# Transformer layer step with stick-breaking and dilated attention over prompt and samples

A Trainium2 kernel in raw Bass, and a series of changes to it. Each change is traced through the code, then its result is given.

Each engine runs its own instruction stream, and counted semaphores such as `copied`, `probable`, `turned` and `summed` order every access that crosses streams. `attention` alternates a stick-breaking phase ("sb") and a dilated phase ("dl") for four head pairs; each phase has `NS` = 40 slots and treats 16 score rows kept in `work`. The vector engine copies scores from PSUM into a row, and the scalar engine applies `Exp` in `soften`. For dilated rows the vector engine inverts the sum in `running_sum` and the scalar engine scales the row in `normalise`; for stick-breaking rows a reversed scan, a subtraction and a second `Exp` follow. The tensor engine waits for `probable` before it turns the rows for the value products, while projections, gating, sample tokens and the output stage are interleaved with or follow these phases.

## The inputs

The reference program's inputs, by name, type and shape:

~~~text
x_prompt: float32 [1, 1024, 1024]
x_sample: float32 [8, 8, 1024]
cache_k_sb: float32 [1, 20, 128, 8, 64]
cache_v_sb: float32 [1, 20, 128, 8, 64]
cache_k_dil: float32 [1, 8, 256, 8, 64]
cache_v_dil: float32 [1, 8, 256, 8, 64]
page_table: int32 [8, 2]
pre_norm_w: float32 [1, 1024]
w_in: float32 [1, 1024, 4096]
sb_bias: float32 [1, 8]
sb_norm_w: float32 [1, 512]
dil_norm_w: float32 [1, 512]
w_out: float32 [1, 1024, 1024]
post_norm_w: float32 [1, 1024]
~~~

## The kernel

This version passes the check below. Parts that the changes do not touch are left out, as marked.

~~~python
import concourse.bass as bass
from concourse import mybir
from contextlib import ExitStack
F32 = mybir.dt.float32
F32R = mybir.dt.float32r
I32 = mybir.dt.int32
ACT = mybir.ActivationFunctionType
ALU = mybir.AluOpType
AX = mybir.AxisListType
P = 128
D = 1024
NK = D // P
HD = 64
NPAIR = 4
SEQ = 1024
NSAMP = 64
DB, DS = 8, 8
TOK = SEQ + NSAMP
NBLK = SEQ // P
EPS = 1e-6
SCALE = HD ** -0.5
FAR = 1e30
LINEAR = 40.0
EXP_LN_SET = 6
CHUNKS = [(0, 384, 384), (384, 384, 384), (768, 256, 320)]
TILE = {"K": 0, "Q": 1, "V": 2, "G": 3}
TILE_COL = {"Q": 0, "K": 512, "V": 1024, "G": 1536}
KINDS = list(TILE)
def _units(order):
    return [(g, k) for g in order for k in range(NK if g[0] in TILE else 1)]
UNITS = _units([("K", 0), ("K", 1), ("TK", 0), ("K", 2), ("Q", 0), ("Q", 1), ("Q", 2), ("V", 0), ("V", 1), ("TV", 0),
# ... lines 32 to 34 left out
UNITS_FIRST = [u for u in UNITS if u[0][0] != "M"]
FIRST_V = UNITS_FIRST.index((("V", 0), 0))
UNITS_LATE = [u for u in UNITS if u[0][0] != "G"]
UNITS_GATE = [u for u in UNITS if u[0][0] == "G"]
LAST_AT = {2: (("M", 0), 0), 6: (("M", 1), 0)}
def last_units(s):
    return UNITS_GATE[2 * s:2 * s + 2] + ([LAST_AT[s]] if s in LAST_AT else [])
def _order(units, small):
    out = []
    for u in units:
        if u and (u[0][0] not in TILE) == small and u[0] not in out:
            out.append(u[0])
    return out
BIG = _order(UNITS, False)
SMALL = _order(UNITS, True)
SMALL_FIRST = _order(UNITS_FIRST, True)
NBIG, NSMALL = len(BIG), len(SMALL)
PAIRS = (6, 7, 5, 4, 3, 2, 1, 0)
ROWS = [(h, n) for n in PAIRS for h in range(2)]
PIECES = [(n, c) for n in PAIRS for c in range(n // 4 + 1)]
NPIECES = 2 * len(PIECES)
STEPS = [(h, g, c) for g in (3, 2, 1, 0) for h in range(2) for c in range(g + 1)]
NROWS, NSTEPS = len(ROWS), len(STEPS)
STEP_END = {(h, g): STEPS.index((h, g, g)) + 1 for h in range(2) for g in range(4)}
FOLD_OF = [(0, 1), (1, 1), (0, 0), (1, 0)]
FOLD_END = [STEP_END[(h, 2 * c)] for h, c in FOLD_OF]
ROW_OFF = {}
# ... lines 62 to 65 left out
WORK_LEN = _at
ROW_OFF[0, 4] = ROW_OFF[0, 6]
FREE_AT = {(h, n): (-1, STEP_END[(h, n // 2)]) for h, n in ROWS}
FREE_AT[0, 4] = (0, STEP_END[(0, 3)])
FREE_AT[0, 6] = (-1, STEP_END[(0, 2)])
K_LOADS, V_LOADS = (16, 8), (17, 9)
TOKENS = [4, 5, 6, 7, 0, 1, 2, 3]
NS = 2 * NSTEPS
HIGH_AT = {14 + 2 * e: e for e in range(8)}
PIECE_SLOT = [-15, -12, -9, -6, 2, 5, 8, 11, 14, 17, 20, 22]
LEAD_FROM = NS + PIECE_SLOT[0]
ROW_SLOT = [PIECE_SLOT[PIECES.index((n, n // 4))] + 2 * h for h, n in ROWS]
def pieces_at(s):
    return [(off, p) for off in (0, 1) for p, at in enumerate(PIECE_SLOT) if at == s - NS * off]
def rows_at(s, lag):
    return [(off, r) for off in (0, 1) for r, at in enumerate(ROW_SLOT) if at + lag == s - NS * off]
def piece_columns(p):
    n, c = PIECES[p]
    return min(512, P * (n + 1) - 512 * c)
def step_columns(k):
    _, g, c = STEPS[k]
    return 512 if c < g else 384
def unit_cost(u):
    if u is None:
        return 0.5
    (kind, j), _ = u
    if kind in TILE:
        return 3 * CHUNKS[j][2]
    return 2048 if kind == "M" else 800
# ... lines 95 to 118 left out
SHARE = {"first": shares(UNITS_FIRST[FIRST_V:], True), "main": shares(UNITS, False), "late": shares(UNITS_LATE, False, 1.2), "last": [last_units(s) for s in range(NS)]}
def finished(units):
    return [u[0] for u in units if u and (u[0][0] not in TILE or u[1] == NK - 1)]
ENDED = {name: [finished(units) for units in share] for name, share in SHARE.items()}
FIRST = finished(UNITS_FIRST[:FIRST_V])
ENDED["first"][LEAD_FROM - 1] = [("Q", 2)]
def turn_order(name):
    out = [("T" + k, j) for k in "K" for j in range(3)] if name == "first" else []
    for s in range(NS):
        if name != "first" and s % 2 == 0:
            out.append(("T", s // 2))
        out += [u[0] for u in SHARE[name][s] if u and u[0][0] not in TILE]
    return out
TURNS = {name: turn_order(name) for name in SHARE}
def big_no(ph, group):
    return NBIG * ph + BIG.index(group)
def small_no(ph, group):
    if isinstance(ph, int) and ph == 0:
        return SMALL_FIRST.index(group)
    if isinstance(ph, int) and ph >= 8:
        return NSMALL * 8 - 2 + 2 * (ph - 8) + group[1]
    return NSMALL * ph - 2 + SMALL.index(group)
def before(x, n):
    return isinstance(x, int) and x < n
def hymba_step(nc, x_prompt, x_sample, cache_k_sb, cache_v_sb, cache_k_dil, cache_v_dil, page_table,
# ... lines 144 to 147 left out
    with stack:
        main = ExitStack()
        def sb(name, shape, dt=F32, ctx=stack):
            return ctx.enter_context(nc.sbuf_tensor(name, shape, dt))
        def sem(name):
            return stack.enter_context(nc.semaphore(name))
# ... lines 154 to 225 left out
        ps = [stack.enter_context(nc.psum_tensor(n, s, F32)) for n, s in
# ... lines 227 to 321 left out
        def hold(eng, name):
            eng.sem_inc(held[name], 1)
        def row_tile(r):
            h, n = ROWS[r]
            return work[:, ROW_OFF[h, n]:ROW_OFF[h, n] + P * (n + 1)]
        def turn_bank(name, item):
            return sc_bank[:, 2 + TURNS[name].index(item) % 2, :]
        def phase_of(kind, i):
            return 2 * i + (1 if kind == "sb" else 2)
        def projections(kind, i, units, units_before):
            ph = phase_of(kind, i)
            if kind == "sb":
                return (ph, 1, i, units), (ph - 1, 0, i, units_before)
            return (ph, 0, i + 1, units), (ph - 1, 1, i, units_before)
        def ended_at(now, then, s, lag):
            t = s - lag
            if t >= 0 and now[3] == "last" and ENDED["last"][t] and ENDED["last"][t][0][0] == "G":
                return then[0:3] + (("last", ENDED["last"][t]),)
            if t >= 0:
                return now[0:3] + ((now[3], ENDED[now[3]][t]),)
            return then[0:3] + ((then[3], ENDED[then[3]][t + NS]),)
        def row_of(kind, i, off):
            if off == 0:
                return kind, i
            return ("dl", i) if kind == "sb" else ("sb", i + 1)
        def chunk_of(ph, j):
            c = 1 - j
            return slice(512 * c, 512 * c + 512)
        def mix(br, i):
            return bass.ds(i + 4 * br, 1) if not isinstance(i, int) else slice(i + 4 * br, i + 4 * br + 1)
# ... lines 352 to 354 left out
            def load_tile(ph, br, i, kind):
                for h in range(2):
                    n = 4 * ph + TILE[kind]
                    if not (isinstance(n, int) and n < 1):
                        sp.wait_ge(w_set, 2 * n - 1 + h)
                        hold(sp, "sp")
                    col = i * P + (4 * 512 * br + TILE_COL[kind])
                    sp.dma_start(w_raw[:, h], w_view[:, 4 * h:4 * h + 4, bass.ds(col, P)]).then_inc(w_loaded[h], 16)
# ... lines 363 to 378 left out
            def keep(ph, br, i, j):
                c = 1 - j
                sp.wait_ge(gated_set, 2 * (ph - 1) + j + 1)
                hold(sp, "sp")
                dst = mixed[bass.ds(i + 4 * br, 1), :, 4 * c:4 * c + 4, :].rearrange("e p t c -> (e p) t c")
                sp.dma_start(dst, gated[:, br, chunk_of(ph, j)].rearrange("p (t c) -> p t c", t=4)).then_inc(y_kept, 16)
# ... lines 385 to 412 left out
            def body(i, last):
                projection_traffic(2 * i + 1, 1, i, None if last else (0, i + 1))
                if not last:
                    projection_traffic(2 * i + 2, 0, i + 1, (1, i + 1))
# ... lines 417 to 422 left out
            def load_wo(e):
                sp.dma_start(wo_raw[:, e, :], wo_view[:, e, :]).then_inc(wo_in[e], 16)
            def load_paged(i, kv):
                cols = slice(i * P, i * P + P)
                for n in range(16):
                    src = pool_rows[kv][bass.ds(page_of[n], 1), :, cols].rearrange("a p c -> (a p) c")
                    sp.dma_start((kc0, vc0)[kv][:, n, :], src).then_inc((k_in, v_in)[kv][0], 16)
            def load_windows(i, kv):
                cols = slice(i * P, i * P + P)
                for b in range(DB):
                    src = win_rows[kv][b, :, cols].rearrange("(g p) c -> p g c", p=P)
                    sp.dma_start((kc1, vc1)[kv][:, 2 * b:2 * b + 2, :], src).then_inc((k_in, v_in)[kv][1], 16)
            def load_new(i, br):
                sp.dma_start(v_new[:, br, :], rows_s[br][1][:, :, i * P:i * P + P]).then_inc(v_in[br], 16)
            def load_terms(i):
                sp.dma_start(s_table[:], c_sample_table[i:i + 1].rearrange("a p x n -> (a p) x n")).then_inc(s_table_in, 16)
# ... lines 439 to 456 left out
            def residual_in(n):
                t, b = TOKENS[n], n % 2
                sp.dma_start(x_out[:, b], xp[t * P:t * P + P, :]).then_inc(x2_in[b], 16)
            def output_rows(n):
                t, b = TOKENS[n], n % 2
                sp.wait_ge(out_sum, n + 1)
                sp.dma_start(yp[t * P:t * P + P, :], m_out[:, b]).then_inc(y_out[b], 16)
            def load_y(n):
                t, b = TOKENS[n], n % 2
                if n >= 2:
                    sp.wait_ge(yh_set, n - 1)
                    sp.wait_ge(yl_set, n - 1)
                sp.dma_start(y_in[:, b], mixed[0:7, :, t, :].rearrange("e p c -> p e c")).then_inc(y_loaded[b], 16)
# ... lines 470 to 512 left out
        def _(pe):
# ... lines 514 to 616 left out
            def turn_rows(ph, k, name, before_name):
                h, g, c = STEPS[k]
                if c == 0:
                    pe.wait_ge(probable, NROWS * (ph - 1) + max(ROWS.index((h, 2 * g)), ROWS.index((h, 2 * g + 1))) + 1)
                bank_free(ph, name, before_name, TURNS[name].index(("T", k)))
                bank = turn_bank(name, ("T", k))
# ... lines 623 to 647 left out
            def turn_group(j, g, bank):
                for n in range(4 * g, 4 * g + 4):
                    last = mm(bank[:, (n % 4) * P:(n % 4) * P + P], kcs[j % 2][:, n, :], ident, start=True,
                              stop=True, is_transpose=True)
                last.then_inc(kct_turned, 1)
# ... lines 653 to 680 left out
            def sample_turn(j, back):
                pe.wait_ge(s_dve, 5 * j + (4 if back else 1))
                for x in range(3):
                    last = mm(proj_bank[:, 0 if back else 1, x * P:x * P + P], (es if back else zs)[:, x, :], ident,
                              start=True, stop=True, is_transpose=True)
                last.then_inc(s_pe, 1)
# ... lines 687 to 722 left out
            attention("sb", NPAIR - 1, "late", "main")
            attention("dl", NPAIR - 1, "last", "late", lead=False)
            def output(b, first, end):
                for n in range(first, end):
# ... lines 727 to 732 left out
            def start_output(n):
                pe.wait_ge(yl_set, n + 1)
                if n >= 2:
                    pe.wait_ge(out_norm, n - 1)
# ... lines 737 to 770 left out
        def _(act):
# ... lines 772 to 774 left out
            def evacuate(ph, br, i, groups):
                name, groups = groups
                for kind, j in groups:
# ... lines 778 to 780 left out
                    if kind == "M":
# ... lines 782 to 784 left out
                        act.wait_ge(rooted, 4 * (ph - 1) + 2 * j + 1)
                        av(mean_t[:], mean_t[:], ACT.Exp, scale=-0.5).then_inc(rooted, 1)
                        continue
                    if kind in TILE:
                        act.wait_ge(big_done, big_no(ph, (kind, j)) + 1)
                        src = proj_bank[:, BIG.index((kind, j)) % 2, :]
                    if kind == "K":
                        av(k_hi[br][:, c0:c0 + n_p], src[:, 0:n_p], ACT.Copy).then_inc(hi_set, 1)
                    elif kind == "Q":
                        av(q_hi[br][:, c0:c0 + n_p], src[:, 0:n_p], ACT.Copy,
                           scale=(SCALE if br == 0 else -SCALE)).then_inc(hi_set, 1)
                    elif kind == "G":
                        n = 3 * ph + j
# ... lines 798 to 801 left out
                    else:
# ... lines 803 to 807 left out
                        nb = n_p // P
                        ins = av(stage[:, m % 2, 0:nb, :].rearrange("p b c -> p (b c)"), src[:, 0:n_p], ACT.Copy)
                        if j == 2:
                            ins = av(stage[0:NSAMP, m % 2, 2, :], src[0:NSAMP, 2 * P:3 * P], ACT.Copy)
                        ins.then_inc(stage_v, 1)
                        b0 = c0 // P
                        av(v_st[br][:, b0:b0 + nb, 0:4:3, :], src[:, 0:n_p].rearrange("p (b h d) -> p b h d", b=nb, h=2),
                           ACT.Copy).then_inc(hi_set, 1)
            def follow(ph, br, i, groups):
                for kind, j in groups[1]:
                    if kind == "G":
                        n, n_p = 3 * ph + j, CHUNKS[j][1]
                        act.wait_ge(gate_act, 3 * n + 2)
                        av(turn[:, j % 2, 0:n_p], turn[:, j % 2, 0:n_p], ACT.Exp, scale=-1.0).then_inc(gate_act, 1)
            def fold(ph, which):
                h, c = FOLD_OF[which]
                own, other = slice(HD * h, HD * h + HD), slice(HD * (1 - h), HD * (1 - h) + HD)
                act.wait_ge(summed, NSTEPS * (ph - 1) + FOLD_END[which])
                act.wait_ge(gated_set, 2 * (ph - 1) + (1 - c) + 1)
                av(head_t[own, 512 * c:512 * c + 512], o_bank[other, which % 2, :], ACT.Copy).then_inc(fold_hi, 1)
            def load_table(h, head):
                act.dma_start(tables[:, h], c_prompt_table[bass.ds(head, 1)].rearrange("a p n -> (a p) n")).then_inc(table_in[h], 16)
            def copy_window(i, b, kv):
                src = win_rows[kv][bass.ds(2 * i + b, 1)]
                act.dma_start(win_out[kv][bass.ds(2 * i + b, 1), 0:win, :], src).then_inc(rows_out, 16)
            def token_stats(t):
# ... lines 834 to 837 left out
                if t >= 1:
                    act.wait_ge(x_sum, 3 * t)
                av(junk[0:rows, :], x_in[t][0:rows], ACT.Square, accum_out=small[0:rows, c:c + 1]).then_inc(x_sum, 1)
                act.wait_ge(x_sum, 3 * t + 1)
                av(small[0:rows, c + 1:c + 2], small[0:rows, c:c + 1], ACT.Ln, scale=1.0 / D,
                   bias=eps_c[0:rows, 0:1]).then_inc(x_sum, 1)
                act.wait_ge(x_sum, 3 * t + 2)
                av(small[0:rows, c + 2:c + 3], small[0:rows, c + 1:c + 2], ACT.Exp, scale=-0.5).then_inc(x_sum, 1)
            act.wait_ge(consts_set, 1)
            token_stats(0)
            token_stats(1)
            for t in range(9):
                rows = P if t < 8 else NSAMP
                if t + 2 < 9:
                    token_stats(t + 2)
                for half in range(2):
                    n = 2 * t + half
                    act.wait_ge(x_turned, n + 1)
                    av(h_hi[:, 4 * half:4 * half + 4, t * P:t * P + rows],
                       sc_bank[:, n % 3, :].rearrange("p (b n) -> p b n", b=4)[:, :, 0:rows], ACT.Copy).then_inc(hh_set, 1)
                if t in (5, 8):
                    evacuate(0, 0, 0, ("first", [("K", t // 3 - 1)]))
            for group in FIRST[2:]:
                evacuate(0, 0, 0, ("first", [group]))
            def high_part(a, k, name):
                n = step_columns(k)
                act.wait_ge(turned, NSTEPS * a + k + 1)
                if not (before(a, 1) and k < 2):
                    act.wait_ge(summed, NSTEPS * a + k - 1)
                av(a_hi[:, k % 2, 0:n], turn_bank(name, ("T", k))[:, 0:n], ACT.Copy).then_inc(high_set, 1)
            def soften(kind, i, r):
                row, n = row_tile(r), P * (ROWS[r][1] + 1)
                h, m = ROWS[r]
                act.wait_ge(copied, NPIECES * (phase_of(kind, i) - 1) + 2 * PIECES.index((m, m // 4)) + h + 1)
                if kind == "dl":
                    if r >= 4:
                        act.wait_ge(probable, NROWS * (phase_of(kind, i) - 1) + r - 3)
                    av(row, row, ACT.Exp, scale=-1.0, bias=small[:, 4 + r % 4:5 + r % 4],
                       accum_out=small[:, 8 + r % 4:9 + r % 4]).then_inc(dl_exp, 1)
                    return
                tmp = sums[:, r % 2, 0:n]
                if not (before(i, 1) and r < 2):
                    act.wait_ge(sb_diff, NROWS * i + r - 1)
                av(tmp, row, ACT.Exp).then_inc(sb_exp, 1)
                act.wait_ge(sb_exp, NROWS * i + r + 1)
                av(tmp, tmp, ACT.Ln, bias=one_c[:, 0:1]).then_inc(sb_ln, 1)
            def normalise(i, r):
                act.wait_ge(dl_rec, NROWS * i + r + 1)
                av(row_tile(r), row_tile(r), ACT.Copy, scale=small[:, 8 + r % 4:9 + r % 4]).then_inc(probable, 1)
            def probability(i, r):
                act.wait_ge(sb_diff, NROWS * i + r + 1)
                av(row_tile(r), row_tile(r), ACT.Exp).then_inc(probable, 1)
            def copy_keys(n, bank):
                g = n % 4
                act.wait_ge(kct_turned, n + 1)
                av(kct[:, 4 * g:4 * g + 4, :].rearrange("p n c -> p (n c)"), bank, ACT.Copy).then_inc(kct_set, 1)
            def sample_soften(j):
                act.wait_ge(s_dve, 5 * j + 1)
                av(es[:], es[:], ACT.Exp).then_inc(s_act, 1)
                act.wait_ge(s_act, 3 * j + 1)
                av(es[:], es[:], ACT.Ln, bias=one_c[:, 0:1]).then_inc(s_act, 1)
            def sample_weights(j):
                act.wait_ge(s_dve, 5 * j + 4)
                av(us[:], us[:], ACT.Exp).then_inc(s_act, 1)
            def sample_exp(j):
                act.wait_ge(s_dve, 5 * j + 2)
                av(es[:].rearrange("p x n -> p (x n)"), proj_bank[:, 1, 0:384], ACT.Exp, scale=-1.0,
                   bias=small[:, 22:23], accum_out=small[:, 23:24]).then_inc(s_act, 1)
            def sample_copy(j):
                act.wait_ge(s_pe, 4 * j + 3)
                av(us[:].rearrange("p x n -> p (x n)"), proj_bank[:, 0, 0:384], ACT.Copy).then_inc(s_act, 2)
            def high(n, src=None):
                if n >= 2:
                    act.wait_ge(out_done, n - 1)
                if src is None:
                    act.wait_ge(y_loaded[n % 2], 16 * (n // 2 + 1))
                    av(y_hi[:, n % 2, 0:7], y_in[:, n % 2], ACT.Copy)
                    act.wait_ge(gated_set, 17 if n < 4 else 18)
                    av(y_hi[:, n % 2, 7], gated[:, 1, TOKENS[n] * P:TOKENS[n] * P + P], ACT.Copy).then_inc(yh_set, 1)
                    return
                av(y_hi[:, n % 2], src, ACT.Copy).then_inc(yh_set, 1)
            def output_weight(e):
                act.wait_ge(wo_in[e], 16)
                av(wo_hi[:, e, :], wo_raw[:, e, :], ACT.Copy).then_inc(wo_hi_set, 1)
            def attention(kind, i, units, units_before, first=0, last=False):
                ph = phase_of(kind, i)
                now, then = projections(kind, i, units, units_before)
                for s in range(first, NS):
                    if first == 0 and s % 2 == 0:
                        high_part(ph - 1, s // 2, units)
                    for off, r in rows_at(s, 1):
                        if not (last if off else first):
                            soften(*row_of(kind, i, off), r)
                    follow(*ended_at(now, then, s, 1))
                    evacuate(*ended_at(now, then, s, 0))
                    for off, r in rows_at(s, 4):
                        k_, i_ = row_of(kind, i, off)
                        if k_ == "sb" and not (last if off else first):
                            probability(i_, r)
                    for off, r in rows_at(s, 3):
                        k_, i_ = row_of(kind, i, off)
                        if k_ == "dl" and not (last if off else first):
                            normalise(i_, r)
                    if units_before is not None and not (kind == "sb" and before(i, 1)) and s == 0:
                        fold(ph - 1, 3)
                    for f in range(3):
                        if first == 0 and s == 2 * FOLD_END[f] + 1:
                            fold(ph, f)
                    if last and s in HIGH_AT:
                        if HIGH_AT[s] == 0:
                            act.wait_ge(big_done, NBIG * 8)
                        output_weight(HIGH_AT[s])
                    if last and s in (29, 32):
                        for g in (0, 1) if s == 29 else (2, 3):
                            copy_keys(g, proj_bank[:, g % 2, :])
                    if last and s == 35:
                        evacuate(2 * NPAIR + 1, 0, 0, (None, [("M", 0)]))
                    if last and s == 38:
                        high(0)
                    if first == 0 and s in (12, 32):
                        copy_window(i, 0 if kind == "sb" else 1, 0 if s == 12 else 1)
                    if kind == "dl" and first == 0 and not last and s == 26:
                        load_table(0, 2 * i + 2)
                        load_table(1, 2 * i + 3)
                if last:
                    fold(ph, 3)
            load_table(0, 0)
            load_table(1, 1)
            attention("dl", -1, "first", None, first=LEAD_FROM)
            attention("sb", 0, "main", "first")
            attention("dl", 0, "main", "main")
            with act.Fori(1, NPAIR - 1) as i:
                attention("sb", i, "main", "main")
                attention("dl", i, "main", "main")
            attention("sb", NPAIR - 1, "late", "main")
            attention("dl", NPAIR - 1, "last", "late", last=True)
            def output_norm(n):
                b = n % 2
                act.wait_ge(out_done, n + 1)
                if n >= 2:
                    act.wait_ge(y_out[b], (n - b) * 8)
                c = 12 + 4 * b
                bank = sc_bank[:, 2 * b:2 * b + 2, :].rearrange("p a n -> p (a n)")
                av(m_out[:, b], bank, ACT.Square, accum_out=small[:, c:c + 1]).then_inc(out_root, 1)
                act.wait_ge(out_root, 3 * n + 1)
                av(small[:, c + 1:c + 2], small[:, c:c + 1], ACT.Ln, scale=1.0 / D, bias=eps_c[:, 0:1]).then_inc(out_root, 1)
                act.wait_ge(out_root, 3 * n + 2)
                av(small[:, c + 2:c + 3], small[:, c + 1:c + 2], ACT.Exp, scale=-0.5).then_inc(out_root, 1)
            def keys_turned(j):
                for g in range(4):
                    copy_keys(4 * j + g, proj_bank[:, g % 2, :])
            def sample_tile(n):
# ... lines 990 to 1002 left out
                if j == 7:
# ... lines 1004 to 1007 left out
                    act.wait_ge(s_gate, 4)
                    av(g_all[:], g_all[:], ACT.Exp, scale=-1.0).then_inc(s_gate, 1)
                    act.wait_ge(s_root, 2)
                    t = t_all[:].rearrange("p e n -> p (e n)")
                    av(t, o_bank[:, 1, :], ACT.Ln, bias=eps_c[:, 0:1]).then_inc(s_root, 1)
                    act.wait_ge(s_root, 3)
                    av(t, t, ACT.Exp, scale=-0.5).then_inc(s_root, 1)
                else:
                    keys_turned(j + 1)
# ... lines 1017 to 1023 left out
        def _(dve):
            ve = nc.vector
            def last_of(ph):
                return isinstance(ph, int) and ph == 2 * NPAIR - 1
            def evacuate(ph, br, i, groups):
# ... lines 1029 to 1031 left out
                def kept(x):
                    return samp[:, mix(br, i), x, :].rearrange("p a n -> p (a n)")
                for kind, j in groups:
# ... lines 1035 to 1052 left out
                    elif kind == "Q":
                        c = SCALE if br == 0 else -SCALE
                        ins = ve.scalar_tensor_tensor(q_lo[br][:, c0:c0 + n_p], src[:, 0:n_p], c,
                                                      q_hi[br][:, c0:c0 + n_p].bitcast(F32), ALU.mult, ALU.subtract)
                        if j == 2:
                            ins = ve.tensor_scalar(kept(0), tail, c, None, ALU.mult)
                    elif kind == "V":
                        ins = ve.tensor_copy(turn[:, (3 + j) % 2, 0:n_all], src[:, 0:n_all])
                    elif kind == "G":
# ... lines 1062 to 1064 left out
                        if j == 2:
                            dve.wait_ge(gate_mul, 3 * ph + 1)
                        ve.tensor_scalar(turn[:, j % 2, 0:n_p], src[:, 0:n_p], -1.0, LINEAR, ALU.mult, ALU.min).then_inc(gate_min, 1)
                        ins = ve.tensor_copy(t, src[:, 0:n_p])
                        if j == 2:
# ... lines 1070 to 1084 left out
            def follow(ph, br, i, groups):
                for kind, j in groups[1]:
                    if kind == "M":
                        gate_chunk(ph, j, *gate_of[0])
            def finish(ph, br, i, groups):
                for kind, j in groups[1]:
                    if kind == "G":
# ... lines 1092 to 1095 left out
                        dve.wait_ge(big_free, big_no(ph, (kind, j)) + 1)
                        ve.tensor_tensor(g, g, turn[:, j % 2, 0:n_p], ALU.mult).then_inc(gate_mul, 1)
            def gate_chunk(ph, j, br, tile):
                n = 2 * (ph - 1) + j
                cs = chunk_of(ph, j)
                dve.wait_ge(rooted, 2 * n + 2)
                ve.tensor_tensor(head_t[:, cs], head_t[:, cs], mean_t[:], ALU.mult).then_inc(normed, 1)
                dve.wait_ge(normed, n + 1)
                y = gated[:, br, cs]
                ve.scalar_tensor_tensor(y, head_t[:, cs], norm_w[:, tile], y, ALU.mult, ALU.mult).then_inc(gated_set, 1)
            def fold(ph, which):
                h, c = FOLD_OF[which]
                rows = head_t[HD * h:HD * h + HD, c * 512:c * 512 + 512]
                dve.wait_ge(fold_hi, 4 * (ph - 1) + which + 1)
                ve.tensor_tensor(rows, o_bank[HD * h:HD * h + HD, which % 2, :], rows, ALU.add).then_inc(folded, 1)
# ... lines 1111 to 1113 left out
            def scale_tokens(t):
                rows, c = (P if t < 8 else NSAMP), 12 + 4 * (t % 2)
                dve.wait_ge(x_sum, 3 * t + 3)
                ve.scalar_tensor_tensor(x_in[t][0:rows], x_in[t][0:rows], small[0:rows, c + 2:c + 3], pre_row[0:rows, :],
                                        ALU.mult, ALU.mult).then_inc(x_scaled, 1)
            scale_tokens(0)
            for t in range(9):
# ... lines 1121 to 1137 left out
            def low_part(a, k, name):
                n = step_columns(k)
                dve.wait_ge(high_set, NSTEPS * a + k + 1)
                ve.tensor_tensor(a_lo[:, k % 2, 0:n], turn_bank(name, ("T", k))[:, 0:n], a_hi[:, k % 2, 0:n].bitcast(F32),
                                 ALU.subtract).then_inc(low_set, 1)
            def copy_scores(kind, i, p):
                n, c = PIECES[p]
                a, cols, final = phase_of(kind, i) - 1, piece_columns(p), c == n // 4
                if kind == "sb" and p == 0:
                    ve.tensor_copy(small[:, 20:22], bias_all[:, bass.ds(i * 2, 2)]).then_inc(bias_set, 1)
                    dve.wait_ge(bias_set, i + 1)
                if kind == "dl" and p == 0:
                    for h in range(2):
                        dve.wait_ge(table_in[h], 16 * i + 16)
                for h in range(2):
                    r = ROWS.index((h, n))
                    when, step = FREE_AT[h, n]
                    if c == 0 and not (before(a, 1) and when < 0):
                        dve.wait_ge(turned, NSTEPS * (a + when) + step)
                    dve.wait_ge(scored, NPIECES * a + 2 * p + h + 1)
                    row = row_tile(r)[:, 512 * c:512 * c + cols]
                    if kind == "sb":
                        b, past = small[:, 20 + h:21 + h], cols - P if final else cols
                        if past:
                            ins = ve.tensor_scalar(row[:, 0:past], sc_bank[:, h, 0:past], b, LINEAR, ALU.add, ALU.min)
                        if final:
                            ins = ve.scalar_tensor_tensor(row[:, past:cols], sc_bank[:, h, past:cols], b, mask_t[:], ALU.add, ALU.min)
                        ins.then_inc(copied, 1)
                        continue
                    hold(dve, "dve")
                    low = small[:, 4 + r % 4:5 + r % 4] if c == 0 else small[:, r % 4:r % 4 + 1]
                    at = 1024 - P * (n + 1) + 512 * c
                    ins = ve.tensor_tensor_reduce(out=row, in0=sc_bank[:, h, 0:cols], in1=tables[:, h, at:at + cols],
                                                  scale=1.0, scalar=3.0 * FAR, op0=ALU.add, op1=ALU.min, accum_out=low)
                    ins.then_inc(row_min if c == 1 else copied, 1)
                if kind == "dl" and c == 1:
                    for h in range(2):
                        r = ROWS.index((h, n))
                        dve.wait_ge(row_min, 8 * i + r + 1)
                        ve.tensor_tensor(small[:, 4 + r % 4:5 + r % 4], small[:, 4 + r % 4:5 + r % 4], small[:, r % 4:r % 4 + 1], ALU.min)\
                            .then_inc(copied, 1)
            def running_sum(kind, i, r):
                if kind == "sb":
                    dve.wait_ge(sb_ln, NROWS * i + r + 1)
                    back = sums[:, r % 2, 0:P * (ROWS[r][1] + 1)][:, ::-1]
                    ve.tensor_tensor_scan(back, back, back, 0.0, ALU.add, ALU.max).then_inc(sb_sum, 1)
                    return
                dve.wait_ge(dl_exp, NROWS * i + r + 1)
                ve.reciprocal(small[:, 8 + r % 4:9 + r % 4], small[:, 8 + r % 4:9 + r % 4]).then_inc(dl_rec, 1)
            def prepare(j):
                i, br = j // 2, j % 2
                q = samp[:, i + 4 * br, 0, :]
                ve.tensor_copy(k_s[:], samp[:, i + 4 * br, 1, :])
                ve.tensor_copy(q_bd[0:HD, 0, :], q[0:HD])
                ve.tensor_copy(q_bd[HD:P, 1, :], q[HD:P]).then_inc(qbd_set, 1)
            def sample_terms(j):
                i, br = j // 2, j % 2
                past, new = proj_bank[:, 0, 0:256], proj_bank[0:NSAMP, 0, 256:384]
                if br == 0:
                    ve.memset(zs[HD:P, 2, :], -FAR)
                    dve.wait_ge(s_pe, 4 * j + 1)
                    for h in range(2):
                        b = bias_all[:, 2 * i + h:2 * i + h + 1]
                        hs = slice(h * HD, h * HD + HD)
                        ve.tensor_scalar(zs[:, 0:2, hs], past.rearrange("p (g n) -> p g n", g=2)[:, :, hs], b, None, ALU.add)
                        ins = ve.scalar_tensor_tensor(zs[0:NSAMP, 2, hs], new[:, hs], b[0:NSAMP], s_mask[:], ALU.add, ALU.add)
                    ins.then_inc(z_set, 1)
                    dve.wait_ge(z_set, i + 1)
                    ve.tensor_scalar(es[:], zs[:], LINEAR, None, ALU.min).then_inc(s_dve, 1)
                else:
                    dve.wait_ge(s_table_in, 16 * (i + 1))
                    ve.memset(zs[HD:P, 2, :], FAR)
                    dve.wait_ge(s_pe, 4 * j + 1)
                    ve.tensor_tensor(zs[:, 0:2, :].rearrange("p x n -> p (x n)"), past,
                                     s_table[:, 0:2, :].rearrange("p x n -> p (x n)"), ALU.add)
                    ve.tensor_tensor(zs[0:NSAMP, 2, :], new, s_table[0:NSAMP, 2, :], ALU.add).then_inc(s_dve, 1)
            def sample_linear(j):
                dve.wait_ge(s_act, 3 * j + 2)
                ve.tensor_tensor(es[:], es[:], zs[:], ALU.max).then_inc(s_dve, 2)
            def sample_subtract(j):
                dve.wait_ge(s_pe, 4 * j + 3)
                ve.tensor_tensor(us[:].rearrange("p x n -> p (x n)"), zs[:].rearrange("p x n -> p (x n)"),
                                 proj_bank[:, 1, 0:384], ALU.subtract).then_inc(s_dve, 1)
            def sample_min(j):
                dve.wait_ge(s_pe, 4 * j + 2)
                ve.tensor_reduce(small[:, 22:23], proj_bank[:, 1, 0:384], AX.X, ALU.min).then_inc(s_dve, 1)
            def sample_normal(j):
                dve.wait_ge(s_act, 3 * j + 1)
                ve.reciprocal(small[:, 23:24], small[:, 23:24]).then_inc(s_dve, 1)
                dve.wait_ge(s_dve, 5 * j + 3)
                ve.tensor_scalar(es[:], es[:], small[:, 23:24], None, ALU.mult).then_inc(s_dve, 1)
            def sample_result(j, bank):
                dve.wait_ge(s_pe, 4 * j + 4)
                out = o_all[:, j // 2 + 4 * (j % 2), :]
                ve.tensor_copy(out[0:HD], bank[0:HD, 0:HD])
                ve.tensor_copy(out[HD:P], bank[HD:P, HD:P]).then_inc(s_dve, 1)
            def attention(kind, i, units, units_before, first=0, last=False):
                ph = phase_of(kind, i)
                now, then = projections(kind, i, units, units_before)
                if first == 0:
                    gate_of[0] = (1, mix(0, i + 3)) if kind == "sb" else (0, mix(0, i))
                for s in range(first, NS):
                    if first == 0 and s % 2 == 0:
                        low_part(ph - 1, s // 2, units)
                    for off, p in pieces_at(s):
                        if not (last if off else first):
                            copy_scores(*row_of(kind, i, off), p)
                    for off, r in rows_at(s, 2):
                        if not (last if off else first):
                            running_sum(*row_of(kind, i, off), r)
                    finish(*ended_at(now, then, s, 2))
                    follow(*ended_at(now, then, s, 1))
# ... lines 1250 to 1264 left out
                if last:
                    fold(ph, 3)
            attention("dl", -1, "first", None, first=LEAD_FROM)
            attention("sb", 0, "main", "first")
            attention("dl", 0, "main", "main")
            with dve.Fori(1, NPAIR - 1) as i:
                attention("sb", i, "main", "main")
                attention("dl", i, "main", "main")
            attention("sb", NPAIR - 1, "late", "main")
            attention("dl", NPAIR - 1, "last", "late", last=True)
            def output_scale(n):
                b = n % 2
                dve.wait_ge(out_root, 3 * n + 3)
                c = 12 + 4 * b
                bank = sc_bank[:, 2 * b:2 * b + 2, :].rearrange("p a n -> p (a n)")
                ve.scalar_tensor_tensor(m_out[:, b], bank, small[:, c + 2:c + 3], post_row[:], ALU.mult, ALU.mult)\
                    .then_inc(out_norm, 1)
            def sample_tile(n):
# ... lines 1283 to 1299 left out
                else:
                    ve.tensor_scalar(g_all[:], gate_in, -1.0, LINEAR, ALU.mult, ALU.min).then_inc(s_gate, 1)
                    dve.wait_ge(s_gate, 3)
                    ve.scalar_tensor_tensor(g_all[:], gate_in, -1.0, g_all[:], ALU.mult, ALU.max).then_inc(s_gate, 1)
                    dve.wait_ge(s_gate, 5)
                    ve.tensor_tensor(g_all[:], g_all[:], gate_in, ALU.mult).then_inc(s_gate, 1)
                    dve.wait_ge(s_gate, 6)
                    ve.tensor_tensor(g_all[:], g_all[:], norm_w[:].rearrange("p (e a) -> p e a", a=1).to_broadcast((P, 8, NSAMP)), ALU.mult)\
                        .then_inc(s_gate, 1)
                sample_result(j, o_bank[:, 0, 0:P])
                if j == 7:
                    dve.wait_ge(s_dve, 5 * j + 5)
                    ve.tensor_tensor(t_all[:], o_all[:], o_all[:], ALU.mult).then_inc(s_root, 1)
                    dve.wait_ge(s_root, 4)
                    ve.tensor_tensor(o_all[:], o_all[:], t_all[:], ALU.mult).then_inc(s_gated, 1)
                    dve.wait_ge(s_gated, 1)
                    ve.tensor_tensor(gated_s[:, :, 0:NSAMP], o_all[:], g_all[:], ALU.mult).then_inc(s_gated, 1)
            gate_in = samp[:, :, 2, :]
            for n in range(8):
# ... lines 1319 to 1325 left out
        def _(pool):
# ... lines 1327 to 1340 left out
            def split_after(ph, kind, j, h):
                if kind in TILE and j == 2:
                    if TILE[kind] < 2:
                        split(ph, KINDS[TILE[kind] + 2], h)
                    elif not (isinstance(ph, int) and ph == 2 * NPAIR - 1):
                        split(ph + 1, KINDS[TILE[kind] - 2], h)
            def join_k(ph, br, j):
                c0, n_p, _ = CHUNKS[j]
                pool.wait_ge(big_free, big_no(ph, ("K", j)) + 1)
                if not before(ph, 1):
                    pool.wait_ge(gate_mul, 3 * ph)
                gp.tensor_tensor(turn[:, j % 2, 0:n_p], k_hi[br][:, c0:c0 + n_p].bitcast(F32),
                                 k_lo[br][:, c0:c0 + n_p].bitcast(F32), ALU.add).then_inc(turn_set, 1)
            def square_chunk(ph, j):
# ... lines 1355 to 1359 left out
                cs = chunk_of(ph, j)
                gp.tensor_tensor(mean_t[:], head_t[:, cs], head_t[:, cs], ALU.mult).then_inc(squared, 1)
            def difference(i, r):
                pool.wait_ge(sb_sum, NROWS * i + r + 1)
                gp.tensor_tensor(row_tile(r), row_tile(r), sums[:, r % 2, 0:P * (ROWS[r][1] + 1)], ALU.subtract)\
                    .then_inc(sb_diff, 1)
# ... lines 1366 to 1417 left out
            def residual(n, rows=P):
                b = n % 2
                pool.wait_ge(out_norm, n + 1)
                pool.wait_ge(x2_in[b], 8 * (n - b) + 16)
                gp.tensor_tensor(m_out[0:rows, b], m_out[0:rows, b], x_out[0:rows, b], ALU.add).then_inc(out_sum, 1)
# ... lines 1423 to 1438 left out
    def term(dist, slope):
        n = sum((dist >= 0) & (dist % r == 0) & (dist <= w) for w, r in ((128, 1), (512, 4), (2048, 16)))
        n = n.astype(np.int64)
        return np.where(n > 0, slope * dist - np.log(np.maximum(n, 1)), 1e30).astype(np.float32)
# ... lines 1443 to 1459 left out
_INS = ["x_prompt", "x_sample", "cache_k_sb", "cache_v_sb", "cache_k_dil", "cache_v_dil", "page_table", "pre_norm_w",
        "w_in", "sb_bias", "sb_norm_w", "dil_norm_w", "w_out", "post_norm_w"]
_OUTS = [(1, 1024, 1024), (8, 8, 1024), (1, 1, 1024, 8, 64), (1, 1, 1024, 8, 64), (1, 8, 8, 8, 64), (1, 8, 8, 8, 64),
         (1, 1, 1024, 8, 64), (1, 1, 1024, 8, 64), (1, 8, 264, 8, 64), (1, 8, 264, 8, 64)]
def kernel(**inputs):
# ... lines 1465 to 1472 left out
    for name, a in given.items():
        arrays[f"in_{name}_dram"] = a
        args.append(nc.dram_tensor(f"in_{name}_dram", a.shape, _mybir.dt.from_np(a.dtype), kind="ExternalInput").ap())
    for i, shape in enumerate(_OUTS):
        args.append(nc.dram_tensor(f"out_{i}_dram", shape, _mybir.dt.float32, kind="ExternalOutput").ap())
# ... lines 1478 to 1481 left out
~~~

## The check

Each version is built for the chip and then run in the instruction-level simulator with its race detector on. The run must end, and the outputs must be finite and agree with the reference within bounds. A version can fail by a data race (a PSUM bank conflict among them), a semaphore race, a deadlock, NaN or inf, wrong values, a read of memory that it has not written, or a refusal by the build. The simulator fills memory that was never written with NaN and refuses most reads of bytes that still belong to an earlier tile.

## Change 1, to the kernel above

~~~diff
--- before.py
+++ after.py
@@ -870,8 +870,6 @@
                 h, m = ROWS[r]
                 act.wait_ge(copied, NPIECES * (phase_of(kind, i) - 1) + 2 * PIECES.index((m, m // 4)) + h + 1)
                 if kind == "dl":
-                    if r >= 4:
-                        act.wait_ge(probable, NROWS * (phase_of(kind, i) - 1) + r - 3)
                     av(row, row, ACT.Exp, scale=-1.0, bias=small[:, 4 + r % 4:5 + r % 4],
                        accum_out=small[:, 8 + r % 4:9 + r % 4]).then_inc(dl_exp, 1)
                     return
@@ -881,9 +879,6 @@
                 av(tmp, row, ACT.Exp).then_inc(sb_exp, 1)
                 act.wait_ge(sb_exp, NROWS * i + r + 1)
                 av(tmp, tmp, ACT.Ln, bias=one_c[:, 0:1]).then_inc(sb_ln, 1)
-            def normalise(i, r):
-                act.wait_ge(dl_rec, NROWS * i + r + 1)
-                av(row_tile(r), row_tile(r), ACT.Copy, scale=small[:, 8 + r % 4:9 + r % 4]).then_inc(probable, 1)
             def probability(i, r):
                 act.wait_ge(sb_diff, NROWS * i + r + 1)
                 av(row_tile(r), row_tile(r), ACT.Exp).then_inc(probable, 1)
@@ -934,10 +929,6 @@
                         k_, i_ = row_of(kind, i, off)
                         if k_ == "sb" and not (last if off else first):
                             probability(i_, r)
-                    for off, r in rows_at(s, 3):
-                        k_, i_ = row_of(kind, i, off)
-                        if k_ == "dl" and not (last if off else first):
-                            normalise(i_, r)
                     if units_before is not None and not (kind == "sb" and before(i, 1)) and s == 0:
                         fold(ph - 1, 3)
                     for f in range(3):
@@ -1182,8 +1173,11 @@
                     back = sums[:, r % 2, 0:P * (ROWS[r][1] + 1)][:, ::-1]
                     ve.tensor_tensor_scan(back, back, back, 0.0, ALU.add, ALU.max).then_inc(sb_sum, 1)
                     return
+                row = row_tile(r)
                 dve.wait_ge(dl_exp, NROWS * i + r + 1)
                 ve.reciprocal(small[:, 8 + r % 4:9 + r % 4], small[:, 8 + r % 4:9 + r % 4]).then_inc(dl_rec, 1)
+                dve.wait_ge(dl_rec, NROWS * i + r + 1)
+                ve.tensor_scalar(row, row, small[:, 8 + r % 4:9 + r % 4], None, ALU.mult).then_inc(probable, 1)
             def prepare(j):
                 i, br = j // 2, j % 2
                 q = samp[:, i + 4 * br, 0, :]
~~~

The change moves the scaling of dilated rows from `normalise` on the scalar engine into `running_sum` on the vector engine, and drops the `probable` wait from `soften`. Two things are to be checked: whether `running_sum` finishes reading `small[:, 8 + r % 4]` before `soften` of row `r + 4` writes it, and whether `probable`, now raised by two engines, still counts rows in order across phases.

The vector queue holds the reciprocal and multiply of row r at slot `ROW_SLOT[r]` + 2: -10 to -2 for rows 0 to 3, then 7, 9, 13, 15, 16, 18, 19, 21 for rows 4 to 11. `soften` of row r + 4 first waits on `copied` for that row's last vector copy. Those copies stand at 5, 5, 11, 11, then 14, 14, 17, 17, 20, 20, 22, 22, always in a later slot. The Trainium skill's page "PSUM — Partial Sum Buffer" calls the VectorE and ScalarE queues strict FIFO, and `copied` rises by two per piece in that queue's order. The multiply's read therefore precedes the `accum_out` write, and the wait on `dl_rec` puts the reciprocal before the multiply.

`probable` gets 16 scalar increments per stick-breaking phase and 16 vector increments per dilated phase. The last `probability` is issued in scalar slot 28, ahead of dilated row 0's Exp in slot 29, whose `dl_exp` the multiply needs. Dilated row 15 is multiplied in vector slot 26; the next phase's first `probability` needs `sb_diff`, hence the scan in vector slot 30. The counts keep row order.

Verdict: it passes the check.

Result: the version passed the check.

## Change 2, to the kernel above

~~~diff
--- before.py
+++ after.py
@@ -870,8 +870,6 @@
                 h, m = ROWS[r]
                 act.wait_ge(copied, NPIECES * (phase_of(kind, i) - 1) + 2 * PIECES.index((m, m // 4)) + h + 1)
                 if kind == "dl":
-                    if r >= 4:
-                        act.wait_ge(probable, NROWS * (phase_of(kind, i) - 1) + r - 3)
                     av(row, row, ACT.Exp, scale=-1.0, bias=small[:, 4 + r % 4:5 + r % 4],
                        accum_out=small[:, 8 + r % 4:9 + r % 4]).then_inc(dl_exp, 1)
                     return
~~~

The change removes from `soften` the wait on `probable` that precedes the dilated `Exp` for rows from the fifth on. Two things are to be checked: whether `attention` issues `normalise` of row `r - 4` ahead of `soften` of row `r` in every slot, and whether that read of `small[:, 8 + r % 4]` is known to be complete before `accum_out` writes the column.

`normalise` of row r - 4 is issued in scalar slot `ROW_SLOT[r - 4]` + 3 and `soften` of row r in `ROW_SLOT[r]` + 1. For rows 12 to 15 that gives 17, 19, 20, 22 against 21, 23, 23, 25; row 8 has 8 against 15 and row 11 has 16 against 20. The read leads in the queue.

Completion is a separate matter: `soften` itself waits on `sb_exp` between two activations of this queue. `normalise` signals on `probable`, which the scalar engine now sees only indirectly. For row 15, `copied` comes from a vector copy in slot 22, behind `low_part` of step 11. That waits for `high_set` from `high_part`, at the head of scalar slot 22; row 11's Copy comes later in that slot. Row 12's `dl_rec`, awaited in slot 23, reaches no further, and `turned` in slot 24 does not vouch for row 11 either.

Row 15's `accum_out` thus writes row 11's column of `small` with no semaphore behind the scale read, which is a data race. The strict FIFO scalar queue fixes the order of issue; the race detector asks for a semaphore as proof of completion, and none is left.

Verdict: it fails with a data race.

Result: the version failed with a data race.

~~~text
RaceCondition: Single-core race (core 0)
WRITE(small) without proper synchronization with prior op READ(small) which is Activation instruction #217, but this WRITE is only synchronized with Activation instructions through #216.
Prior Instruction I-6933 : ACT Activation wait:S[dl_rec]>=12 out=[dt.float32@work_set+5248:[[10624, 128], [1, 384]]] in=[dt.float32@work_set+5248:[[10624, 128], [1, 384]], 0, dt.float32@small_set+11:[[24, 128], [1, 1]], 0] func=ActivationFunctionType.Copy  update:S[probable]++1
Current Instruction I-6947 : ACT Activation wait:S[copied]>=48 out=[dt.float32@work_set+6272:[[10624, 128], [1, 128]], dt.float32@small_set+11:[[24, 128], [1, 1]]] in=[dt.float32@work_set+6272:[[10624, 128], [1, 128]], dt.float32@small_set+7:[[24, 128], [1, 1]], -1, 0] func=ActivationFunctionType.Exp  update:S[dl_exp]++1
~~~

## Change 3, on top of change 1

~~~diff
--- before.py
+++ after.py
@@ -870,6 +870,8 @@
                 h, m = ROWS[r]
                 act.wait_ge(copied, NPIECES * (phase_of(kind, i) - 1) + 2 * PIECES.index((m, m // 4)) + h + 1)
                 if kind == "dl":
+                    if r >= 4:
+                        act.wait_ge(probable, NROWS * (phase_of(kind, i) - 1) + r - 3)
                     av(row, row, ACT.Exp, scale=-1.0, bias=small[:, 4 + r % 4:5 + r % 4],
                        accum_out=small[:, 8 + r % 4:9 + r % 4]).then_inc(dl_exp, 1)
                     return
~~~

The change puts the wait on `probable` back into `soften` for dilated rows from the fifth on, with the scaling in `running_sum` on the vector engine. Two things are to be checked: whether the vector engine reaches the `probable` increment of row `r - 4` without needing scalar work issued after this wait, and whether the count `NROWS * (phase_of(kind, i) - 1) + r - 3` identifies that row.

On the vector engine, `running_sum` of rows 0 to 11 stands in slots -10, -8, -4, -2, 7, 9, 13, 15, 16, 18, 19, 21. The last copies for rows 4 to 15 stand in slots 5, 5, 11, 11, 14, 14, 17, 17, 20, 20, 22, 22, so the copy for row r always lies behind the multiply of row r - 4. In `soften` the restored wait follows `act.wait_ge(copied, ...)`, which that copy satisfies. The vector queue is strict FIFO, so every wait in front of the multiply, `dl_exp` and `dl_rec` included, has been passed by then. No scalar instruction issued later is needed, and no circle can close.

`phase_of("dl", i)` is 2i + 2, so the count starts from 16 * (2i + 1): 16 rows for each earlier phase. Row r - 4 brings it to that plus r - 3; for i = 0 and r = 4 this is 17. The preceding stick-breaking row 15 is issued in scalar slot 28, before dilated row 0's Exp in slot 29, on which its multiply depends. The next stick-breaking increment comes in scalar slot 32, after the last dilated `soften` in slot 25. The value names the intended row.

Verdict: it passes the check.

Result: the version passed the check.
